# A change to a kernel

A Trainium2 kernel in raw Bass. Each change is traced through the code before it is run; then its result is given, and at the end why.

## The inputs

From the reference program:

~~~python
D_MODEL = 1024
BATCH = 1
SEQ = 512
DEPTH = 1
MEM_LEN = 256
A_HEADS = 8
A_HEAD_DIM = 64
A_WIDTH = A_HEADS * A_HEAD_DIM
MOBA_BLOCK = 256
MOBA_TOPK = 3
Q_BLOCK = 128
G_HEADS = 4
G_WIDTH = D_MODEL - A_WIDTH
G_HEAD_V = G_WIDTH // G_HEADS
G_KEY_WIDTH = G_WIDTH // 2
G_HEAD_K = G_KEY_WIDTH // G_HEADS
G_GATE_RANK = 16
G_GATE_NORM = 16.0
G_CHUNK = 64
MIX_WIDTH = A_WIDTH + G_WIDTH
IN_SPLITS = (A_WIDTH, A_WIDTH, A_WIDTH, G_KEY_WIDTH, G_KEY_WIDTH, G_WIDTH, G_GATE_RANK, G_WIDTH)
IN_COLS = 3 * A_WIDTH + 2 * G_KEY_WIDTH + G_WIDTH + G_GATE_RANK + G_WIDTH
X_HEADS = 4
X_HEAD_DIM = D_MODEL // X_HEADS
D_FF = 4 * D_MODEL
RP_BUCKETS = 32
RP_MAX_DIST = 128
EPS = 1e-6
GMLP_WIDTH = 512
GMLP_GROUPS = 4
GMLP_GROUP_DIM = GMLP_WIDTH // GMLP_GROUPS
CHUNK = 128
ATTN_PATTERNS = ((128, 1), (512, 4), (2048, 16))
N_ATTN_GROUPS = len(ATTN_PATTERNS)
HEADS_PER_GROUP = 4
HEAD_DIM = 128
ATTN_GROUP_WIDTH = HEADS_PER_GROUP * HEAD_DIM
ROPE_DIM = HEAD_DIM // 4
def setup_inputs(seed=0):
    out = dict(first_inputs(seed))
    for name, value in second_inputs(seed + 1).items():
        if name != "x":
            out[name + "_2"] = value
    return out
def setup_inputs(seed=0):
    import zlib
    import numpy as np
    out = dict(_drawn_inputs(seed))
    spreads = {}
    factors = {'norm_xattn': 8.0,
     'norm_mem': 6.001,
     'b_gate_2': 8.0,
     'ln_v_bias_2': 5.854,
     'norm_mlp': 3.855}
    for name, (base, spread) in spreads.items():
        noise = np.random.default_rng([zlib.crc32(name.encode()), seed]).standard_normal(out[name].shape)
        drawn = base * np.exp(spread * noise) if base else spread * noise
        out[name] = __import__('jax').numpy.asarray(drawn.astype(out[name].dtype))
    for name, factor in factors.items():
        out[name] = (out[name] * factor).astype(out[name].dtype)
    return out
~~~

## The kernel

This version passes the check below. Parts that the changes do not touch are left out, as marked.

~~~python
import math
from contextlib import ExitStack
from itertools import chain
import numpy as np
import concourse.bass as bass
from concourse import mybir
F32 = mybir.dt.float32
F32R = mybir.dt.float32r
I32 = mybir.dt.int32
ACT = mybir.ActivationFunctionType
ALU = mybir.AluOpType
AX = mybir.AxisListType
P = 128
T = 512
TT = T // P
D = 1024
KC = D // P
M = 256
MT = M // P
A_HEADS, A_DIM = 8, 64
G_HEADS, G_DK, G_DV, G_RANK = 4, 64, 128, 16
# ... lines 22 to 25 left out
B_HEADS, B_DIM = 4, 128
PATTERNS = 3
RADIUS = 64
ROPE_DIM = 32
ROPE_THETA = 500000.0
EPS = 1e-6
MASKED = -1e30
RP_BUCKETS, RP_MAX_DIST = 32, 128
LEVELS = (64, 32, 16, 8, 4, 2, 1)
# ... lines 35 to 76 left out
GOES_ON = (2, 4, 5, 6)
class Unit:
    def __init__(self, n, slot, source, load):
        self.n, self.slot, self.source, self.load = n, slot, source, load
class Step:
# ... lines 82 to 88 stand in the diff
        self.rows, self.half, self.bank, self.blk, self.mid = rows, half, bank, blk, mid
        self.first, self.splits = first, splits
        self.ready, self.qk_ready, self.after = ready, qk_ready, after
        self.tiles, self.gains, self.chunks, self.row, self.row_n = tiles, gains, chunks, row, row_n
        self.of = of
        self.fused = fused
        self.units, self.tiles_free, self.held = units, tiles_free, held
        self.roped, self.packed, self.rstd, self.xn, self.hi, self.xrows, self.smax, self.merged = (
            roped, packed, rstd, xn, hi, xrows, smax, merged)
        self.part, self.sum_a, self.sq = part, sum_a, sq
# ... lines 99 to 104 stand in the diff
class Schedule:
    def __init__(self):
        self.items, self.body, self.open = [], None, []
        self.fills, self.counts = [0] * 8, {}
        self.group, self.loaded = 0, []
# ... lines 110 to 112 left out
        self.mine, self.coming = [], [self.unit(("first", t)) for t in range(4)]
# ... lines 114 to 126 left out
        self.counts[name] = c[0] + n
# ... lines 128 to 130 left out
    def add(self, kind, banks=(), counts=(), **more):
        fields = dict(more)
        for name, n in dict(counts).items():
            fields[name] = self.count(name, n)
        st = Step(kind, list(banks), [self.fill(b) for b in banks], **fields)
        (self.items if self.body is None else self.body).append(st)
        return st
# ... lines 138 to 150 left out
    def units_of(self, g):
        out, first = [], self.n_units
# ... lines 153 to 185 left out
        self.before = (list(self.fills), dict(self.counts), self.group, self.n_units, self.n_raw, self.n_down)
        self.again = [u.slot for u in self.coming]
    def end_loop(self):
        fills, counts, group, n_units, n_raw, n_down = self.before
# ... lines 190 to 211 left out
        self.slot = (self.again[-1] + 1) % 8
        self.items.append((self.turns, self.body))
        self.loads.append((self.turns, self.body_loads))
        self.body, self.open = None, []
    def gemm(self, *args, **more):
# ... lines 217 to 223 stand in the diff
        self.coming = self.units_of(g + 1) if g + 1 < len(GROUPS) else []
        if self.body is not None and self.group == self.before[2] + 4:
            for u, slot in zip(self.coming, self.again):
                u.slot = slot
        steps = halves * banks
        free = [] if g == 0 else [(b, self.fills_of(b)) for b in ((3, 5) if pairs else (self.last_bank,))]
        for i in range(steps):
            half, b = divmod(i, banks) if not by_tile else (i % 2, i // 2)
            bank = 2 * (b % 2) + half if by_tile else banks_at[b] if banks_at else b
            if pairs and i == 0 and seven(g + 1) and g + 1 not in self.loaded:
                self.add("tsum", held=self.cell(self.coming[0].load, "down"))
            splits_lo = None
            if by_tile:
                self.early_free = free
                splits = [self.split_of(u, free) for u in (self.coming[0:2] if i == 0 else [])]
                splits_lo = splits[0:1]
            elif out == "mix" and blk == 1:
                self.early_free = free
                splits = [self.split_of(u, free) for u in (self.coming[0:2] if i == 0 else [])]
            elif in_parts:
                self.early_free, splits = free, []
            elif halved:
                splits = [self.split_of(u, free) for u in (self.coming if i == 0 else [])]
            elif out == "kx":
                self.early_free, splits = free, []
            elif out == "va":
                self.early_free = free
                splits = [self.split_of(u, free) for u in (self.coming[i:i + 1] if i < 2 else [])]
            elif pairs:
                at_step = {0: self.coming[0:4], 2: self.coming[4:6], 3: self.coming[6:7]}.get(i, [])
                when = [("tile", self.count("tile_done", 0), (2 if i == 3 else 0) + j) for j in range(2)]
                splits = [self.split_of(u, free if i == 0 else [when[j]]) for j, u in enumerate(at_step)]
            else:
                at_step = [u for j, u in enumerate(self.coming) if (0 if fused else j * steps // 4) == i]
                splits = [self.split_of(u, free) for u in at_step]
            counts = {"up": {"sq": 1}, "mix": {"yg": 1}, "merge": {"hi": 1, "merged": 1}, "rope": {"packed": 1}, "vx": {"hi": 1}}.get(out, {})
            together_at = (i % 2 == 1) if pairs else i == steps - 1
            halves_ready = halved if i == steps - 1 else None
            st = self.add("gemm", [bank], counts, out=out, major=major, src=src, rows=rows, half=half,
                          first=(b == 0), splits=splits, splits_lo=splits_lo, units=[self.placed(u) for u in self.mine],
                          ready=ready if i == (1 if pairs else steps - 1 if fused else 0) else None, bank=bank, nth=b, halved=halves_ready, blk=blk, mid=mid, dst=dst, p=p,
                          after=after, part=self.count("lo_a", 0))
# ... lines 266 to 272 left out
            elif fused or pairs:
                together.append(st)
                st.fused = together if together_at else None
                st.first = i < 2
                if together_at:
                    together = []
                if pairs and i == 3:
                    st.tiles_free = (0, 1, 2)
# ... lines 281 to 286 stand in the diff
        for _ in steps:
            pass
        out, self.items = self.items, out
        return out
    def products(self, dst, first=False, last=False):
# ... lines 292 to 301 left out
        if last:
            sums, held = None, self.count("lo_a", 4)
            self.add("whole", held=held, sq=squared, dst="act")
        else:
            sums = self.add("sums", counts={"sum_a": 4}, sq=squared, held=self.count("lo_a", 0)).sum_a
            held = self.count("lo_a", 7)
        for j in range(7):
            bank = 4 + 2 * (j % 2)
            banks = (bank, bank + 1)
            splits = []
            for u in self.coming:
                after = place.get(u.slot, -1)
# ... lines 314 to 316 left out
            yield self.add("product", banks, n=j, dst=dst, first=first, last=last, splits=splits,
                           units=[self.placed(self.mine[j])], held=held, of=ends, sum_a=sums, sq=squared)
        self.last_bank = bank + 1
def at(count, turn, plus=0):
    value, growth = count
    if turn is None or growth == 0:
        return value + plus
    assert value + plus > 0
    return turn * growth + (value + plus)
SIDE = (4, 5, 6, 7)
CAUSAL = [(i, k) for i in range(TT) for k in range(i + 1)]
BAND = [(n // 2, (n + 1) // 2) for n in range(2 * TT - 1)]
# ... lines 329 to 334 stand in the diff
def make_schedule():
    s = Schedule()
    s.applied, s.scaled_at, s.rstd_at, s.gained = [None] * TT, [None] * TT, {}, {}
    s.turned, s.added = {}, {}
    def go(steps, n):
        for _ in range(n):
            next(steps, None)
    def scale_rms(src, tt, at_):
# ... lines 343 to 345 left out
    def scale_by(src, tt):
        st = s.add("scale", counts={"rstd": 1, "xn": 1}, src=src, n=tt)
        if tt == 0:
            s.scaled = st.xn
    def scale(src, tt, at_):
        scale_rms(src, tt, at_)
        scale_by(src, tt)
    def transposed(tiles, gains, dst, src, of=None):
        chunks = [4, 5, 6, 7, 0, 1, 2, 3] if src == "mix" else list(range(KC))
        st = s.add("turn", range(KC), {"hi": KC}, tiles=tiles, gains=gains, dst=dst, src=src, chunks=chunks,
                   ready=all_out() if src == "mix" else None, of=of)
# ... lines 357 to 371 stand in the diff
    def apply(mode, tt, halves=(0, 1)):
        counts = {"final": {"xn": 1}, "mix": {"xrows": 2}, "last": {}}[mode]
        from_psum = mode == "mix"
        st = s.add("apply", (), counts, mode=mode, n=tt, chunks=halves, rstd=[s.rstd_at[mode, tt], 0],
                   made=None if from_psum else [s.gained[mode, tt], 0], ready=s.gained[mode, tt] if from_psum else None)
        s.applied[tt] = st.xrows
        s.scaled_at[tt] = st.xn
    def again(tt):
        made = [s.counts.get("sq_sum", 0), 0]
        guard(("again", tt), ("sq_sum", made), (tt, tt + 1), EPS)
        st = s.add("again", (), {"rstd": 1, "sq_sum": 2}, n=tt, xrows=s.applied[tt], mean=s.added["again", tt])
        s.rstd_at["again", tt] = st.rstd[0]
    def gain(tt):
        st = s.add("gain", (), {"xn": 2}, n=tt, rstd=[s.rstd_at["again", tt], 0])
# ... lines 386 to 388 left out
        st = s.add("turn2", (b, b + 1), mode=mode, n=tt, xn=s.scaled_at[tt])
        s.turned[tt] = st
        return filled_by(st)
    def turned(tt, sides=(0, 1), lowered_too=True):
# ... lines 393 to 396 left out
    def lowered(tt, sides=(0, 1)):
# ... lines 398 to 400 left out
        for tt in range(TT):
# ... lines 402 to 407 left out
    def filled_by(st):
        return [(b, f, 1) for b, f in zip(st.banks, st.fill)]
    def run_mlp(dst, after_last, last):
        def up(after=None):
            s.gemm("up", "T", "act", pairs=True, dst=dst, after=after)
        def down(first=False):
# ... lines 414 to 418 left out
        down(first=True)
        up()
        down()
        s.begin_loop((CHUNKS - 4) // 2)
        for _ in range(2):
            up()
            down()
        s.end_loop()
        up()
# ... lines 428 to 434 stand in the diff
    act_ready = norm("norm_mix", "act", of="opening")
    s.add("start", n=1, splits=[s.split_of(u, []) for u in s.coming[1:4]])
    s.gemm("glaqk", "T", "act", ready=act_ready, fused=True)
    s.add("relbias", (7,))
    qk_ready = ready()
    s.glr = s.add("glr", (4,))
    steps = s.bank_steps("vg", "tok", "act")
# ... lines 442 to 444 left out
    last = len(LEVELS)
    s.levels = {last: s.add("level", SIDE, n=last, qk_ready=qk_ready)}
    go(steps, 4)
    steps = chain(s.bank_steps("rg", "tok", "act"), s.bank_steps("qa", "T", "act"), s.bank_steps("ka", "T", "act"),
                  s.bank_steps("va", "tok", "act", banks_at=(0, 1, 2, 0)))
# ... lines 450 to 472 left out
    for tt in range(MT):
# ... lines 474 to 487 left out
        st = s.add("mem_turn", banks, {"hi": len(chunks)}, chunks=chunks, xn=s.scaled)
# ... lines 489 to 499 left out
    steps = chain(s.bank_steps("kx", "T", "memT", ready=mem_ready, blk=0, banks_at=(0, 1, 0, 1)),
                  s.bank_steps("kx", "T", "memT", blk=1, banks_at=(0, 1, 0, 1)),
                  s.bank_steps("vx", "tok", "memT", banks=2, blk=0), s.bank_steps("vx", "tok", "memT", banks=2, blk=1))
# ... lines 503 to 531 left out
    st = s.add("og_turn", (4, 5, 6, 7), {"hi": 4})
# ... lines 533 to 542 left out
        st = s.add("ca_qk", banks, {"smax": 1, "nmax": 1}, h=h, rstd=x_rstd)
# ... lines 544 to 548 left out
    steps = s.bank_steps("qx", "T", "act", ready=act_ready, blk=0)
# ... lines 550 to 555 left out
    steps = s.bank_steps("qx", "T", "act", blk=1)
# ... lines 557 to 566 left out
    xo = s.ahead(s.bank_steps("add", "tok", "mid", dst="x", blk=0, in_parts=True))
# ... lines 568 to 582 left out
    tile_by_tile(s.bank_steps("add", "tok", "mid", dst="x", blk=1), lambda tt: scale("x", tt, "evac"))
# ... lines 584 to 586 left out
    roped = [None]
    def project(p, halved=None, of=None):
        for dst in ("q", "k"):
# ... lines 590 to 593 left out
        for tt in range(TT):
# ... lines 595 to 610 left out
        of = []
# ... lines 612 to 628 left out
        steps = project(p + 1) if p + 1 < PATTERNS else s.bank_steps("v", "tok", "act")
# ... lines 630 to 653 left out
    steps = s.bank_steps("gate", "T", "act", blk=0)
    go(steps, 4)
    s.add("ybsum", ready=attended)
    steps = s.bank_steps("gate", "T", "act", blk=1)
# ... lines 658 to 670 left out
    first = list(s.bank_steps("mix", "tok", "act", ready=merged_ready, blk=0))
    guard("mix", ("sq_mix", first[-1].yg), (4, 8), EPS)
    steps, turned_at = s.bank_steps("mix", "tok", "act", blk=1), []
    for tt in range(TT):
        st = next(steps)
# ... lines 676 to 688 left out
        else:
            s.add("split", splits=[s.split_of(s.coming[3], s.early_free)])
    next(steps, None)
    of = []
    s.add("half", of=of, ready=turned_at[0] + turned_at[1], banks_of=(0, 2))
    turned_at.append(turn2("mix", 3))
    turned(3)
# ... lines 696 to 713 stand in the diff
    s = make_schedule()
    with ExitStack() as ctx:
        def sem(name):
            return ctx.enter_context(nc.semaphore(name))
        slab_bytes = 212800 + 8 * 1024
# ... lines 719 to 749 left out
        row = const("row", [D])
        eps = const("eps", [1])
        sumsq = const("sumsq", [16])
        lnv = const("lnv", [16])
        rstd = const("rstd", [16])
# ... lines 755 to 762 left out
        nmax = const("nmax", [A_HEADS, TT])
# ... lines 764 to 823 left out
        sq = place("sq", "v", [4, T])
# ... lines 825 to 855 left out
        gained = {"final": y, "mix": h_tok, "last": h_tok}
        psum = ctx.enter_context(nc.psum_tensor("banks", [P, 8, 512], F32))
        bias_dram = nc.dram_tensor("bias_dram", [A_HEADS, REL], F32).ap()
        skew_dram = nc.dram_tensor("skew_dram", [A_HEADS, P, REL], F32).ap()
        stat_dram = nc.dram_tensor("stat_dram", [PATTERNS, T, B_HEADS * 2], F32).ap()
        share_dram = nc.dram_tensor("share_dram", [PATTERNS, T * B_HEADS], F32).ap()
        bank_done = [sem(f"bank_done{b}") for b in range(8)]
        bank_free = [sem(f"bank_free{b}") for b in range(8)]
# ... lines 864 to 872 left out
        hi_a, lo_a, sum_a = sem("hi_a"), sem("lo_a"), sem("sum_a")
# ... lines 874 to 887 left out
        smax, shares_made, row_scored = sem("smax"), sem("shares_made"), sem("row_scored")
# ... lines 889 to 892 left out
        packed, roped = sem("packed"), sem("roped")
# ... lines 894 to 900 left out
        merged = sem("merged")
        stored = sem("stored")
        yb_first = sem("yb_first")
        xg_first, xg_last = sem("xg_first"), sem("xg_last")
        row2_in, row3_in = sem("row2_in"), sem("row3_in")
        out_made = sem("out_made")
        sq_mix, sq_sum, mean_made = sem("sq_mix"), sem("sq_sum"), sem("mean_made")
# ... lines 908 to 983 left out
        def _(sp):
# ... lines 985 to 988 left out
            sp.dma_start(cols[:], a["cols"]).then_inc(cols_in, 16)
            for t in range(4):
                sp.dma_start(w_first[:, t, :], a["weights"][t]).then_inc(first_in[t], 16)
            def load(kind, slot, tile, free, turn):
                wait(sp, lo_w, at(free, turn))
                t = at(tile, turn)
                src = a["weights"][t] if isinstance(t, int) else a["weights"][bass.ds(t, 1)].rearrange("o p w -> p (o w)")
                if kind == "raw":
                    sp.dma_start(w_raw[:, slot, :], src).then_inc(raw_in[slot], 16)
                else:
                    sp.dma_start(w_down[:, slot, :], src).then_inc(down_in[slot], 16)
            n = 0
            while n < len(s.loads):
# ... lines 1002 to 1013 left out
                if s.loads[n][0] == "raw" and turns > 2:
                    with sp.Fori(0, turns) as turn:
                        for kind, slot, tile, free in s.loads[n:n + RAW]:
                            load(kind, slot, [tile[0], RAW], [free[0], RAW], turn)
                    n += RAW * turns
# ... lines 1019 to 1030 stand in the diff
                pe.matmul(out_ap, lhs[0], rhs[0], start=start, stop=False, skip_group_check=goes_on)
                pe.matmul(out_ap, lhs[0], rhs[1], start=False, stop=False, skip_group_check=goes_on)
                return pe.matmul(out_ap, lhs[1], rhs[0], start=False, stop=stop, skip_group_check=goes_on)
            def warm(n):
                pe.wait_ge(pad_made, 2)
# ... lines 1036 to 1039 left out
            def gemm(st, turn):
# ... lines 1041 to 1049 left out
                for k in range(st.rows):
                    tile = k // 2 + st.half * (st.rows // 2)
                    if (st.first or st.fused) and k % 2 == 0:
                        pe.wait_ge(lo_w, at(st.units[tile][0], turn, 1))
                    if st.rows == 4 and st.out == "add" and st.first and st.half == 0 and k == 0:
                        pe.wait_ge(lo_a, at(st.part, turn))
                    if st.ready is not None:
                        wait_ready(pe, st.ready[k:k + 1], turn)
                    for one in st.fused or (st,):
# ... lines 1059 to 1061 left out
                        if k == st.rows - 1:
                            mm.then_inc(bank_done[one.bank], 1)
                    if k % 2 == 1 and tile in st.tiles_free:
                        mm.then_inc(tile_done, 1)
            def contract(st, k, tile, tokens=None):
# ... lines 1067 to 1075 left out
                w = [x_[:, slot, (k % 2) * 512:(k % 2) * 512 + 512] for x_ in (w_hi, w_lo)]
                start, stop = k == 0, k == st.rows - 1
                if st.major == "T":
                    lhs, wide = [x_[:, n * P:n * P + P] for x_ in w], M if st.src == "memT" else T
                    if tokens is not None:
                        return product(psum[:, b, tokens], lhs, [x_[:, tokens] for x_ in act], start, stop)
                    return product(psum[:, b, 0:wide], lhs, act, start, stop)
                if st.out == "v2" and st.p > 0:
# ... lines 1084 to 1090 stand in the diff
                for st in steps:
                    if h == 0:
                        begin(st.bank, st.fill[0], turn)
                    for k in (2 * h, 2 * h + 1):
                        mm = contract(st, k, h)
                    if h == 3:
                        mm.then_inc(bank_done[st.bank], 1)
            def half_of(steps, side, ready, turn):
                tokens = slice(2 * P * side, 2 * P * side + 2 * P)
                wait_ready(pe, ready, turn)
                for st in steps:
                    if side == 0:
                        begin(st.bank, st.fill[0], turn)
                    for k in range(st.rows):
                        if side == 0 and st.nth == 0 and k % 2 == 0:
                            pe.wait_ge(lo_w, at(st.units[k // 2][0], turn, 1))
# ... lines 1107 to 1111 left out
            def handle(st, turn):
# ... lines 1113 to 1117 left out
                elif k == "half":
                    first, end = st.banks_of
                    half_of(st.of[first:end], 0, st.ready, turn)
                elif k == "turn2":
                    src = h_tok if st.mode == "final" else y
# ... lines 1123 to 1385 left out
        def _(act):
            step = [0]
            def then(ins):
                step[0] += 1
                ins.then_inc(act_step, 1)
                act.wait_ge(act_step, step[0])
# ... lines 1392 to 1412 left out
            def gemm(st, turn):
# ... lines 1414 to 1453 left out
                elif st.out == "gate":
# ... lines 1455 to 1459 left out
                    act.activation(gate[st.blk][:, b, :], psum[:, b, :], ACT.Sigmoid,
                                   bias=col("b_gate_2", 4 * st.blk + b)).then_inc(bank_free[b], 1)
# ... lines 1462 to 1466 left out
            def handle(st, turn):
# ... lines 1468 to 1477 left out
                elif k == "product":
# ... lines 1479 to 1481 left out
                    act.wait_ge(sq_made, at(st.sq, turn))
# ... lines 1483 to 1487 left out
                elif k == "whole":
                    act.wait_ge(sq_made, at(st.sq, turn))
                    act.wait_ge(lo_a, at(st.held, turn))
                    for c in range(4):
                        act.activation(act_hi[:, c, :], sq[:, c, :], ACT.Copy).then_inc(hi_a, 1)
                elif k == "split":
                    split(st, turn)
                elif k == "parts":
                    act.wait_ge(sq_made, at(st.sq, turn))
                    for j in range(7):
                        part_hi(st, j, turn)
                elif k == "scale_rms":
                    src, junk = (mem, memn) if st.src == "mem" else (x, y)
# ... lines 1501 to 1506 left out
                        wait_ready(act, st.ready[tt:tt + 1], turn)
                    then(act.activation(junk[:, tt, :], src[:, tt, :], ACT.Square, accum_out=sumsq[:, tt:tt + 1]))
                    rms(slice(tt, tt + 1), D, rstd_made)
                elif k == "rms_x":
                    for tt in range(TT):
# ... lines 1512 to 1519 stand in the diff
                        if st.half == 1:
                            wait_ready(act, st.ready, turn)
                            act.activation(waste[:, 1, :], x[:, tt, :], ACT.Square, scale=D ** -0.5, accum_out=sumsq[:, tt:tt + 1])
                        act.wait_ge((xg_first, xg_last)[st.half], at(st.made, turn, 1))
                    act.activation(waste[:, 0, part], y[:, tt, part], ACT.Square, scale=D ** -0.5, accum_out=halves[st.half]
                                   ).then_inc(sq_sum, 1)
                    act.wait_ge(sq_sum, at(st.sq_sum, turn, 1))
                elif k == "moments":
                    tt = st.n
                    one = lambda t_, n: t_[:, n + tt:n + tt + 1]
                    if st.mode == "mix":
                        act.wait_ge(sq_mix, at(st.yg, turn, 1))
                    act.wait_ge(mean_made, at(st.mean, turn, 1))
                    first = one(sumsq, 4)
# ... lines 1534 to 1540 stand in the diff
                    act.activation(rstd[:, 4:8], lnv[:, 4:8], ACT.Exp, scale=-0.5).then_inc(rstd_made, 1)
                elif k == "again":
                    tt = st.n
                    halves = [sumsq[:, tt:tt + 1], sumsq[:, 12 + tt:13 + tt]]
                    for half in range(2):
                        act.wait_ge(x_rows, at(st.xrows, turn, half + 1))
                        part = slice(512 * half, 512 * half + 512)
                        act.activation(waste[:, 1, part], x[:, tt, part], ACT.Square, scale=D ** -0.5, accum_out=halves[half]
                                       ).then_inc(sq_sum, 1)
                    act.wait_ge(sq_sum, at(st.sq_sum, turn, 2))
                    act.wait_ge(mean_made, at(st.mean, turn, 1))
                    then(act.activation(lnv[:, 4 + tt:5 + tt], halves[1], ACT.Ln, bias=halves[0]))
                    act.activation(rstd[:, 4 + tt:5 + tt], lnv[:, 4 + tt:5 + tt], ACT.Exp, scale=-0.5).then_inc(rstd_made, 1)
# ... lines 1554 to 1580 left out
                elif k == "farexp":
                    act.wait_ge(cum_made, 2)
                    then(act.activation(q_far[:], cum[:], ACT.Exp, scale=1.0 / G_NORM))
                    last = cum[:].rearrange("q c (t n) -> q c t n", t=TT)[:, :, :, P - 1]
# ... lines 1585 to 1610 left out
                elif k == "sa_qk":
                    for head, i, bank, c0, upto in ((0, 3, 0, 0, 1), (1, 3, 2, 0, 2), (0, 2, 1, 0, 4), (0, 0, 1, 3 * P, 4),
# ... lines 1613 to 1615 left out
                        ins = act.activation(p_a[h % 4][:, n * P:(n + i + 1) * P], psum[:, b, c0:c0 + P * (i + 1)], ACT.Exp,
                                             bias=nmax[:, h, i:i + 1], accum_out=den[:, h, i:i + 1])
# ... lines 1618 to 1640 left out
                elif k == "ca_qk":
                    act.wait_ge(smax, at(st.smax, turn, 1))
                    for tt in range(TT):
                        b = st.banks[tt // 2]
                        ins = act.activation(p_x[st.h][:, tt, :], psum[:, b, tt % 2 * M:tt % 2 * M + M], ACT.Exp,
                                             bias=nmax[:, st.h, tt:tt + 1], scale=rstd[:, tt:tt + 1], accum_out=den[:, st.h, tt:tt + 1])
# ... lines 1647 to 1657 left out
                elif k == "bt_qk":
                    act.wait_ge(smax, at(st.smax, turn, 1))
                    for i in range(TT):
                        if st.p == 0:
                            _, lo, w = BAND_PLACES[i]
# ... lines 1663 to 1665 left out
                        ins = act.activation(p_b(st)[:, p0:p0 + w], psum[:, b, c0:c0 + w], ACT.Exp,
                                             bias=nbias[:, st.h, i:i + 1], scale=B_DIM ** -0.5,
# ... lines 1668 to 1693 left out
        def _(dve):
            step = [0]
            def then(ins):
                step[0] += 1
                ins.then_inc(dve_step, 1)
                dve.wait_ge(dve_step, step[0])
# ... lines 1700 to 1704 left out
            def gemm(st, turn):
# ... lines 1706 to 1711 left out
                if plain is not None and not plain[3]:
                    filled()
                    dve.tensor_scalar(plain[0], plain[1], plain[2], None, ALU.mult).then_inc(bank_free[b], 1)
                elif st.out == "vx":
                    part = slice(512 * st.blk, 512 * st.blk + 512)
                    dve.wait_ge(hi_made, at(st.hi, turn, 1))
                    dve.tensor_tensor(vx_lo[:, b, part], psum[:, b, :], vx_hi[:, b, part], ALU.subtract).then_inc(bank_free[b], 1)
                elif st.out == "rg":
                    dve.wait_ge(sig_made, b + 1)
                    dve.tensor_tensor(sg[:, b, :], psum[:, b, :], sg[:, b, :], ALU.mult).then_inc(bank_free[b], 1)
# ... lines 1722 to 1734 stand in the diff
                    if st.nth == TT - 1:
                        split(st, turn)
                elif st.out == "rope":
                    dve.wait_ge(packed, at(st.packed, turn, 1))
                    dve.tensor_copy(per_pattern(qk_b[st.dst][st.p][:, b, :], st.p), natural(psum[:, b, :], st.p)).then_inc(bank_free[b], 1)
                elif st.out == "mix":
                    dve.wait_ge(row_in, 16 * 4)
                    dve.wait_ge(sq_mix, at(st.yg, turn, 1))
                    cols_of = slice(512 * st.blk, 512 * st.blk + 512)
                    dve.tensor_tensor(h_tok[:, st.nth, cols_of], psum[:, b, :], row[:, cols_of], ALU.mult).then_inc(bank_free[b], 1)
                elif st.out == "bra":
                    filled()
                    g = gate[st.half][:, b, :]
                    dve.tensor_tensor(g, psum[:, b, :], g, ALU.mult).then_inc(bank_free[b], 1)
                elif st.out == "merge":
# ... lines 1750 to 1752 left out
                    dve.tensor_tensor(ga, ga, gb, ALU.add).then_inc(merged, 1)
                    split(st, turn)
                    if (st.half, b) == (1, TT - 1):
                        dve.wait_ge(hi_made, at(st.hi, turn, 1))
# ... lines 1757 to 1763 left out
            def handle(st, turn):
                k = st.kind
                if k == "start":
                    split(st, turn)
                    if st.n == 1:
                        dve.wait_ge(glr_hi, 2)
                        for n in range(2):
                            hi, lo = (slice(k * G_RANK, k * G_RANK + G_RANK) for k in (2 * n, 2 * n + 1))
# ... lines 1772 to 1776 left out
                elif k == "product":
                    dst = {"x": x, "y": y}[st.dst]
# ... lines 1779 to 1781 left out
                    for t, b in enumerate(st.banks):
                        dve.wait_ge(bank_done[b], at(st.fill[t], turn, 1))
                        rows, cols = INTO[st.n]
                        part = dst[:, 2 * rows + t, 512 * cols:512 * cols + 512]
                        if st.first and st.dst == "y" and st.n in OPENS:
                            dve.tensor_copy(part, psum[:, b, :]).then_inc(bank_free[b], 1)
                        else:
                            dve.tensor_tensor(part, psum[:, b, :], part, ALU.add).then_inc(bank_free[b], 1)
# ... lines 1790 to 1794 left out
                elif k == "scale":
                    src, dst = (mem, memn) if st.src == "mem" else (x, y)
                    tt = st.n
                    dve.wait_ge(rstd_made, at(st.rstd, turn, 1))
                    dve.tensor_scalar(dst[:, tt, :], src[:, tt, :], rstd[:, tt:tt + 1], None, ALU.mult).then_inc(xn_made, 1)
                elif k == "square" and st.half == 0 and (st.mode, st.n) == ("last", TT - 1):
                    wait_ready(dve, st.ready, turn)
                    dve.wait_ge(row_in, 16 * st.row_n)
                    dve.wait_ge(xg_first, at(st.made, turn))
                    dve.tensor_tensor(h_tok[:, st.n, 0:512], y[:, st.n, 0:512], row[:, 0:512], ALU.mult).then_inc(xg_first, 1)
                elif k == "square" and st.half == 1:
# ... lines 1806 to 1812 stand in the diff
                    r = rstd[:, tt:tt + 1]
                    dve.wait_ge(rstd_made, at(st.rstd, turn, 1))
                    if st.mode == "mix":
                        wait_ready(dve, st.ready, turn)
                    else:
                        dve.wait_ge(xg_first, at(st.made, turn, 1))
                    if st.mode == "final":
                        dve.wait_ge(row2_in, 16)
                        dve.scalar_tensor_tensor(h_tok[:, tt, :], xg[:, tt, :], r, row2[:], ALU.mult, ALU.mult).then_inc(xn_made, 1)
                    elif st.mode == "mix":
                        dve.wait_ge(x_rows, TT)
                        for half in range(2):
                            part = slice(512 * half, 512 * half + 512)
                            dve.scalar_tensor_tensor(x[:, tt, part], xg[:, tt, part], r, x[:, tt, part], ALU.mult, ALU.add
# ... lines 1827 to 1841 stand in the diff
                    dve.wait_ge(row3_in, 16)
                    for half in range(2):
                        part = slice(512 * half, 512 * half + 512)
                        dve.scalar_tensor_tensor(y[:, tt, part], x[:, tt, part], rstd[:, 4 + tt:5 + tt], row3[:, part], ALU.mult, ALU.mult
                                                 ).then_inc(xn_made, 1)
                elif k == "lowered":
                    g = st.half
                    b = st.of.banks[g]
                    dve.wait_ge(hi_made, at(st.made, turn, 1))
                    part = (slice(None), slice(4 * g, 4 * g + 4), slice(st.n * P, st.n * P + P))
                    dve.tensor_tensor(act_lo[part], psum[:, b, :].rearrange("q (c t) -> q c t", c=4), act_hi[part], ALU.subtract
                                      ).then_inc(bank_free[b], 1)
                elif k == "turn":
                    dve.wait_ge(cols_in, 16)
                    for n_c, c in enumerate(st.chunks):
                        b, n = n_c, P * st.tiles
                        dve.wait_ge(hi_made, at(st.hi, turn, n_c + 1))
# ... lines 1859 to 1864 left out
                elif k == "gate":
# ... lines 1866 to 1873 left out
                    for pair in range(2):
                        for tt in range(TT):
                            part = slice(tt * P, tt * P + P)
# ... lines 1877 to 1883 left out
                elif k == "level":
                    dve.wait_ge(own_clear, 1)
                    dve.wait_ge(const_in, 32)
                    if st.n < len(LEVELS):
                        size = LEVELS[st.n]
                        halves = lambda ap: ap.rearrange("q n (b s l) -> q n b s l", s=2, l=size)[:, :, :, 1, :]
# ... lines 1890 to 1904 left out
                elif k == "fardiff":
                    dve.wait_ge(cum_made, 2)
                    for pair in range(2):
                        for tt in range(TT):
                            part = slice(tt * P, tt * P + P)
# ... lines 1910 to 1919 left out
                elif k == "state":
# ... lines 1921 to 1923 left out
                    for j in range(TT - 1):
                        for pair, b in enumerate(st.banks):
                            for kind in range(2):
# ... lines 1927 to 1930 left out
                                else:
                                    ins = dve.scalar_tensor_tensor(new, state[rows, j - 1, pair, kind, :], decay[rows, pair, j:j + 1], found,
# ... lines 1933 to 1937 left out
                elif k == "glaout":
# ... lines 1939 to 1943 left out
                    for i in range(TT):
# ... lines 1945 to 1947 left out
                        for h in range(G_HEADS):
                            part = sg[:, i, h * P:h * P + P]
                            ins = dve.scalar_tensor_tensor(part, psum[:, SIDE[i], h * P:h * P + P], rstd[:, 4 * i + h:4 * i + h + 1], part,
                                                           ALU.mult, ALU.mult)
                        ins.then_inc(bank_free[SIDE[i]], 1)
                elif k == "mem_turn":
                    for n, c in enumerate(st.chunks):
# ... lines 1955 to 1957 left out
                        ins = dve.scalar_tensor_tensor(mem_lo[:, c, :], psum[:, b, n % 2 * M:n % 2 * M + M], col("norm_mem", c), mem_hi[:, c, :],
# ... lines 1959 to 2020 left out
                elif k == "rope":
# ... lines 2022 to 2028 left out
                    for h in range(B_HEADS):
                        rows = slice(ROPE_DIM * h, ROPE_DIM * h + ROPE_DIM)
                        ins = dve.tensor_tensor(per_pattern(qk_b[st.dst][st.p][0:ROPE_DIM, h, :], st.p), natural(pack[rows, :], st.p),
# ... lines 2032 to 2057 left out
                elif k == "joint":
# ... lines 2059 to 2062 left out
                    for p in range(PATTERNS):
                        ins = dve.tensor_tensor(ex[:, p], least[:], low[:, p], ALU.subtract)
                    ins.then_inc(joint_diff, 1)
                    dve.wait_ge(joint_exp, 1)
                    for p in range(PATTERNS):
                        ins = dve.tensor_tensor(zd[:, p], ex[:, p], d_[:, p], ALU.mult)
# ... lines 2069 to 2072 left out
                    for p in range(PATTERNS):
                        ins = dve.tensor_tensor(share[:, p], ex[:, p], zd[:, 0], ALU.mult)
# ... lines 2075 to 2272 left out
    half = ROPE_DIM // 2
# ... lines 2274 to 2291 left out
    for name, r0, rows, c0, n in GROUPS:
# ... lines 2293 to 2301 left out
    up = inputs["w_gate_up"][0]
# ... lines 2303 to 2320 left out
~~~

## The check

Each version is built for the chip and then run in the instruction-level simulator with its race detector on. The run must end, and the outputs must be finite and agree with the reference within bounds. A version can fail by a data race, a semaphore race, a deadlock, NaN or inf, wrong values, a read of memory that it has not written, or a refusal by the build. The simulator fills memory that was never written with NaN and refuses most reads of bytes that still belong to an earlier tile.

## Change 1, to the kernel above

~~~diff
--- before.py
+++ after.py
@@ -82,7 +82,7 @@
     def __init__(self, kind, banks, fill, *, n=0, h=0, p=None, out=None, major=None, src=None, dst=None, rows=KC,
                  half=0, first=False, splits=(), ready=None, bank=0, blk=0, mid=None,
                  after=None, tiles=TT, gains=(), chunks=(), row=None, row_n=0, qk_ready=None,
-                 of=None, fused=(), units=(), tiles_free=(), held=None, roped=None, packed=None, rstd=None, xn=None, hi=None, xrows=None, smax=None, merged=None, nmax=None, part=None, sum_a=None, sq=None, nth=0, halved=False, mode=None, made=None, splits_lo=None, yg=None, banks_of=(0, TT), mean=None, sq_sum=None, last=False):
+                 of=None, fused=(), units=(), tiles_free=(), held=None, roped=None, packed=None, rstd=None, xn=None, hi=None, xrows=None, smax=None, merged=None, nmax=None, part=None, sum_a=None, sq=None, nth=0, halved=False, mode=None, made=None, splits_lo=None, yg=None, banks_of=(0, TT), mean=None, sq_sum=None, last=False, cols_of=(0, 512), third=None):
         self.kind, self.banks, self.fill = kind, banks, fill
         self.n, self.h, self.p = n, h, p
         self.out, self.major, self.src, self.dst = out, major, src, dst
@@ -99,6 +99,7 @@
         self.nth, self.halved, self.mode, self.made = nth, halved, mode, made
         self.yg, self.banks_of = yg, banks_of
         self.last = last
+        self.cols_of, self.third = cols_of, third
         self.mean, self.sq_sum = mean, sq_sum
         self.nmax = nmax
         self.splits_lo = splits if splits_lo is None else splits_lo
@@ -217,7 +218,7 @@
         for _ in self.bank_steps(*args, **more):
             pass
     def bank_steps(self, out, major, src, rows=KC, banks=4, halves=1, ready=None, blk=0, mid=None, dst=None, p=None,
-             after=None, fused=False, pairs=False, by_tile=False, halved=None, of=None, in_parts=False, banks_at=None):
+             after=None, fused=False, pairs=False, by_tile=False, end_in_two=False, halved=None, of=None, in_parts=False, banks_at=None):
         g, together = self.group, []
         self.group += 1
         self.mine = self.coming
@@ -281,6 +282,11 @@
                     self.count("tile_done", 3)
             if i == steps - 1:
                 self.last_bank = bank
+            if i == steps - 1 and end_in_two:
+                st.cols_of = (0, 256)
+                yield st
+                st = self.add("gemm", [SIDE[0]], out=out, major=major, src=src, rows=rows, half=half, splits=[], units=st.units,
+                              bank=SIDE[0], nth=b, blk=blk, dst=dst, halved=None, cols_of=(256, 512))
             yield st
     def ahead(self, steps):
         out, self.items = self.items, []
@@ -329,6 +335,7 @@
 OWN = [(i, i) for i in range(TT)]
 SCORES = (3, 4, 5, 6, 7)
 SCORE_PLACES = [(0, 3, 0, 0), (1, 3, 2, 0), (0, 2, 1, 0), (1, 2, 3, 0), (0, 1, 4, 0), (1, 0, 3, 3 * P), (0, 0, 1, 3 * P), (1, 1, 4, 2 * P)]
+OUT_PARTS = (slice(0, 512), slice(512, D), slice(512, 768), slice(768, D))
 WINDOW = 2 * P
 BAND_PLACES = [(0, RADIUS, WINDOW - RADIUS), (1, 0, WINDOW), (2, 0, WINDOW), (3, 0, WINDOW - RADIUS)]
 PAIRS = [(j, i) for i in range(TT) for j in range(i)]
@@ -357,15 +364,16 @@
         return [(chunks.index(c), st.fill[chunks.index(c)], 1) for c in range(KC)]
     def norm(gain, dst, tiles=TT, of=None):
         return transposed(tiles, [gain] * KC, dst, s.scaled, of)
-    def square(mode, tt, half, st, row_n):
+    def square(mode, tt, half, st, row_n, third=None):
         made = s.count(("xg_first", "xg_last")[half], 1)
         s.gained[mode, tt] = made[0]
-        sq = s.add("square", counts={"sq_sum": 1}, mode=mode, n=tt, half=half, row_n=row_n, made=made, ready=[(st.bank, st.fill[0], 1)])
+        sq = s.add("square", counts={"sq_sum": 1}, mode=mode, n=tt, half=half, row_n=row_n, made=made, ready=[(st.bank, st.fill[0], 1)],
+                   cols_of=st.cols_of, third=third)
         if half == 1 and (mode, tt) not in s.added:
             guard((mode, tt), ("sq_sum", s.first_half), (4 + tt, 5 + tt), EPS * EPS if mode == "final" else EPS)
         s.first_half = sq.sq_sum
-    def guard(what, of, cols_of, plus):
-        s.added[what] = s.add("guard", counts={"mean": 1}, made=of, chunks=cols_of, half=plus).mean
+    def guard(what, of, cols_of, plus, third=None):
+        s.added[what] = s.add("guard", counts={"mean": 1}, made=of, chunks=cols_of, half=plus, third=third).mean
     def moments(mode, tt, yg=None):
         st = s.add("moments", (), {"rstd": 1}, mode=mode, n=tt, yg=yg, mean=s.added["mix" if mode == "mix" else (mode, tt)])
         s.rstd_at[mode, tt] = st.rstd[0]
@@ -428,7 +436,7 @@
         for st in s.products(dst, last=True):
             pass
         after_last(filled_by(st))
-        last(s.bank_steps("add", "tok", "act", rows=4, halves=2, dst=dst, by_tile=True, after=filled_by(st)))
+        last(s.bank_steps("add", "tok", "act", rows=4, halves=2, dst=dst, by_tile=True, end_in_two=(dst == "y"), after=filled_by(st)))
     for tt in range(TT):
         scale("x", tt, "x")
     s.add("start", n=0, splits=[s.split_of(u, []) for u in s.coming[0:1]])
@@ -696,18 +704,23 @@
     s.add("half", of=of, ready=[], banks_of=(2, 4))
     s.gemm("up", "T", "act", pairs=True, halved=turned_at[2] + turned_at[3], of=of)
     def second_end(steps):
-        for tt in range(TT):
+        for tt in range(TT - 1):
             square("last", tt, 0, next(steps), 5)
             if tt >= 1:
-                apply("last", tt - 1, (0,) if tt == TT - 1 else (0, 1))
-            if tt == TT - 1:
-                guard(("last", tt), ("sq_sum", s.first_half), (4 + tt, 5 + tt), EPS)
+                apply("last", tt - 1)
             square("last", tt, 1, next(steps), 5)
-            if tt == TT - 1:
-                apply("last", tt - 1, (1,))
             moments("last", tt)
+        tt = TT - 1
+        square("last", tt, 0, next(steps), 5)
+        apply("last", tt - 1, (0,))
+        s.added["last", tt] = None
+        square("last", tt, 1, next(steps), 5)
+        guard(("last", tt), ("sq_sum", s.first_half), (4 + tt, 5 + tt), EPS, 8 + tt)
+        square("last", tt, 1, next(steps), 5, 12 + tt)
+        apply("last", tt - 1, (1,))
+        moments("last", tt)
         next(steps, None)
-        apply("last", 3)
+        apply("last", tt, (0, 2, 3))
     run_mlp("y", lambda taken: None, second_end)
     return s
 def two_blocks(nc, a, out):
@@ -1019,12 +1032,11 @@
                 else:
                     load(*s.loads[n], None)
                     n += 1
-            for tt in range(TT):
-                for half in range(2):
-                    cols_of = slice(512 * half, 512 * half + 512)
-                    sp.wait_ge(out_made, 2 * tt + half + 1)
-                    sp.dma_start(out[P * tt:P * tt + P, cols_of], x[:, tt, cols_of]).then_inc(stored, 16)
-            sp.wait_ge(stored, 16 * 2 * TT)
+            pieces = [(tt, n) for tt in range(TT) for n in ((0, 1) if tt < TT - 1 else (0, 2, 3))]
+            for k, (tt, n) in enumerate(pieces):
+                sp.wait_ge(out_made, k + 1)
+                sp.dma_start(out[P * tt:P * tt + P, OUT_PARTS[n]], x[:, tt, OUT_PARTS[n]]).then_inc(stored, 16)
+            sp.wait_ge(stored, 16 * len(pieces))
         @block.tensor
         def _(pe):
             def product(out_ap, lhs, rhs, start, stop, goes_on=False):
@@ -1084,7 +1096,8 @@
                     act = [x_.rearrange("q (m r) -> q r m", r=4)[:, n, :] for x_ in act]
                 else:
                     act = [x_[:, n * P:n * P + P] for x_ in act]
-                return product(psum[:, b, :], act, w, start, stop)
+                part = slice(*st.cols_of)
+                return product(psum[:, b, part], act, [x_[:, part] for x_ in w], start, stop)
             def part_of(steps, h, ready, turn):
                 pe.wait_ge(lo_w, at(steps[0].units[h][0], turn, 1))
                 wait_ready(pe, ready, turn)
@@ -1512,8 +1525,10 @@
                         then(act.activation(waste[:, 0, :], x[:, tt, :], ACT.Square, accum_out=sumsq[:, tt:tt + 1]))
                     rms(slice(0, TT), D, rstd_made)
                 elif k == "square":
-                    tt, part = st.n, slice(512 * st.half, 512 * st.half + 512)
+                    tt, part = st.n, slice(512 * st.half + st.cols_of[0], 512 * st.half + st.cols_of[1])
                     halves = [sumsq[:, 4 + tt:5 + tt], sumsq[:, 8 + tt:9 + tt]]
+                    if st.third is not None:
+                        halves[1] = sumsq[:, st.third:st.third + 1]
                     if st.mode != "final":
                         wait_ready(act, st.ready, turn)
                     else:
@@ -1534,7 +1549,8 @@
                     if st.mode == "final":
                         first = one(sumsq, 12)
                         then(act.activation(first, one(sumsq, 0), ACT.Identity, scale=EPS, bias=one(sumsq, 4)))
-                    then(act.activation(one(lnv, 0), one(sumsq, 8), ACT.Ln, bias=first))
+                    last = one(sumsq, 12 if (st.mode, tt) == ("last", TT - 1) else 8)
+                    then(act.activation(one(lnv, 0), last, ACT.Ln, bias=first))
                     act.activation(one(rstd, 0), one(lnv, 0), ACT.Exp, scale=-0.5).then_inc(rstd_made, 1)
                 elif k == "row2":
                     then(act.activation(lnv[:, 4:8], sumsq[:, 0:4], ACT.Ln, bias=eps[:, 0:1]))
@@ -1722,13 +1738,13 @@
                 elif st.out == "add":
                     filled()
                     dst = {"x": x, "y": y}[st.dst]
-                    col0 = 512 * (st.half if st.rows == 4 else st.blk)
+                    col0, (lo, up) = 512 * (st.half if st.rows == 4 else st.blk), st.cols_of
                     if st.after == "x_back":
                         dve.wait_ge(x_back[st.nth], 16)
                     if st.rows == 4 and (st.nth, st.half) == (0, 0):
                         wait_ready(dve, st.after, turn)
-                    part = dst[:, st.nth, col0:col0 + 512]
-                    dve.tensor_tensor(part, psum[:, b, :], part, ALU.add).then_inc(bank_free[b], 1)
+                    part = dst[:, st.nth, col0 + lo:col0 + up]
+                    dve.tensor_tensor(part, psum[:, b, lo:up], part, ALU.add).then_inc(bank_free[b], 1)
                 elif st.out == "up":
                     dve.wait_ge(bank_free[b], at(st.fill[0], turn, 1))
                     dve.tensor_tensor(sq[:, b, :], sq[:, b, :], sq[:, b, :], ALU.mult).then_inc(sq_made, 1)
@@ -1806,7 +1822,8 @@
                     wait_ready(dve, st.ready, turn)
                     dve.wait_ge(row_in, 16 * st.row_n)
                     src = x if st.mode == "final" else y
-                    dve.tensor_tensor(gained[st.mode][:, st.n, 512:D], src[:, st.n, 512:D], row[:, 512:D], ALU.mult).then_inc(xg_last, 1)
+                    part = slice(512 + st.cols_of[0], 512 + st.cols_of[1])
+                    dve.tensor_tensor(gained[st.mode][:, st.n, part], src[:, st.n, part], row[:, part], ALU.mult).then_inc(xg_last, 1)
                     dve.wait_ge(xg_last, at(st.made, turn, 1))
                 elif k == "apply":
                     tt, xg = st.n, gained[st.mode]
@@ -1827,15 +1844,19 @@
                                                      ).then_inc(x_rows, 1)
                         dve.wait_ge(x_rows, at(st.xrows, turn, 2))
                     else:
-                        for half in st.chunks:
-                            part = slice(512 * half, 512 * half + 512)
+                        for n in st.chunks:
+                            part = OUT_PARTS[n]
                             dve.scalar_tensor_tensor(x[:, tt, part], xg[:, tt, part], r, x[:, tt, part], ALU.mult, ALU.add
                                                      ).then_inc(out_made, 1)
                 elif k == "guard":
                     signal, count = st.made
                     dve.wait_ge({"sq_sum": sq_sum, "sq_mix": sq_mix}[signal], at(count, turn, 1))
                     mean = sumsq[:, st.chunks[0]:st.chunks[1]]
-                    dve.tensor_scalar(mean, mean, st.half, None, ALU.add).then_inc(mean_made, 1)
+                    if st.third is not None:
+                        second = sumsq[:, st.third:st.third + 1]
+                        dve.tensor_scalar(mean, mean, second, st.half, ALU.add, ALU.add).then_inc(mean_made, 1)
+                    else:
+                        dve.tensor_scalar(mean, mean, st.half, None, ALU.add).then_inc(mean_made, 1)
                 elif k == "gain":
                     tt = st.n
                     dve.wait_ge(rstd_made, at(st.rstd, turn, 1))
~~~

### Trace

1. The diff, hunk by hunk.
   - `Step`: new fields `cols_of=(0, 512)` and `third=None`.
   - `bank_steps`: `end_in_two`. At i == steps - 1 the step gets columns (0, 256) and a further gemm step is added on bank `SIDE[0]` = 4 with columns (256, 512).
   - `OUT_PARTS`: four slices of the D columns.
   - `square` and `guard`: carry `cols_of` and `third`.
   - `run_mlp`: `end_in_two=(dst == "y")`.
   - `second_end`: the last tile becomes one first-half square, two second-half squares, a three-operand guard and an apply of pieces (0, 2, 3).
   - SP: nine output DMAs instead of eight, counted on `out_made` and `stored`.
   - PE: `contract` narrows PSUM and weight columns by `cols_of`.
   - ACT: `square` takes `part` and an alternative `sumsq` column; `moments` reads `sumsq` column 12 + tt for ("last", 3).
   - DVE: narrower "add" and "square", `OUT_PARTS` in apply, pointer scalar in guard.

2. Does the generator yield as often as `second_end` calls it? With rows=4, halves=2, banks=4, steps = 8. Seven ordinary yields, then `yield st` inside the new branch, then the final `yield st`: nine. `second_end` takes 2 for each of tiles 0, 1, 2 (six), then three: nine. The closing `next(steps, None)` exhausts it. The first MLP has dst "x" and still yields eight.

3. Bank of the added step. By tile, bank = `2 * (b % 2) + half`; i = 7 gives half 1, b 3, bank 3. The added step uses bank 4, last filled by product j = 6, whose `bank = 4 + 2 * (j % 2)` is 4. `self.add` takes a fresh `self.fill(4)`. The product's reader ends with `.then_inc(bank_free[b], 1)`. The PE line that waits for the bank in `gemm` (1041 to 1049) is left out, but `begin(st.bank, st.fill[0], turn)` in the printed siblings has that form. Both halves have N = 256 in one 2 KiB bank, which fits the one-bank rule in the Trainium skill's "PSUM — Partial Sum Buffer".

4. Weights for the added step. `st.first` is False, so `pe.wait_ge(lo_w, ...)` is skipped. `units=st.units` are those of the half=1 steps, and the i = 1 step (half 1, b = 0, first True) waited on the same PE stream for tiles 2 and 3. No later weight group is printed as overwriting them, since `self.coming` is empty once `g + 1 < len(GROUPS)` fails. In `contract`, the lhs comes from `n * P`; `nth=b` = 3 is kept. `[x_[:, part] for x_ in w]` gives 256 columns against `psum[:, b, part]`, 256 as well. Shapes agree.

5. DVE "add": `col0` = 512, `dst[:, 3, 768:1024]` with `psum[:, 4, 256:512]`; the first piece is 512:768 with `psum[:, 3, 0:256]`. Only written columns are read. `filled()` uses the step's bank and fill. `after` defaults to None, and the `(0, 0)` test does not hold for nth 3. Sound.

6. Sums of squares for tile 3. First half goes to `sumsq[:, 7:8]`, the 512:768 piece to column 11, the 768:1024 piece to column 15 (`third` = 12 + 3, in a 16-wide tensor). The guard waits for `sq_sum` at `s.first_half` + 1, where `first_half` was set by the second square. ACT waits on `sq_sum` after each square, so columns 7 and 11 are both complete. The guard writes 7 = 7 + 11 + EPS while ACT may write 15: different bytes. `moments` waits on `mean_made`, then takes Ln of column 15 with bias column 7. All pieces are included once. Column 15's older use in "again" was read under `then`, which waits.

7. Guard operands: `dve.tensor_scalar(mean, mean, second, st.half, ALU.add, ALU.add)`. One [P, 1] SBUF pointer and one immediate, fp32, same start partition. The Vector pages of the Trainium skill allow a scalar to be either kind. The automatic guard in `square` is suppressed because `s.added["last", 3] = None` makes the key present, and the explicit guard overwrites it before `moments` reads it.

8. Output counting: applies for tiles 0, 1, 2 add 6 (tile 2 split as (0,) and (1,)), tile 3 adds 3. SP waits 1 to 9 in the same order: (2,0), (2,1), (3,0), (3,2), (3,3). `stored` reaches 16 × 9. That matches, provided every apply runs.

9. Does the final apply's wait get met? In `square`: `made = s.count(("xg_first", "xg_last")[half], 1)` then `s.gained[mode, tt] = made[0]`, unconditionally, for either half. So the second-half call overwrites the number stored by the first half. `apply` passes `made=[s.gained[mode, tt], 0]`, and DVE does `dve.wait_ge(xg_first, at(st.made, turn, 1))`. A count of `xg_last` is thus used as a threshold on `xg_first`. That is harmless while both halves are squared once per tile.

10. Numbers. Let k be the index of tile 3 on `xg_first`; with one pair per tile for "final" and "last", k = 7.
    - First-half square: made 7; DVE waits `xg_first` ≥ 7 and increments it to 8.
    - Square of 512:768: `xg_last` made 7, `gained` = 7.
    - Square of 768:1024: `xg_last` made 8, `gained` = 8.
    - `apply("last", 3, (0, 2, 3))`: made [8, 0], `at` gives 8 + 1 = 9, so DVE waits `xg_first` ≥ 9.
    The highest value of `xg_first` is 8.

11. Might something later raise it? The only printed increment for tile 3 is the DVE line `.then_inc(xg_first, 1)` for half == 0, already spent. No square follows the apply. The "final" square calls and the other engine's first-half code are left out. The threshold works without them if the two counts run level, as the old apply needed: had `xg_first` trailed, the earlier version would have waited for ever; a lead of one would leave the old wait too weak to cover its tile. The earlier tiles are unaffected: tile 2 has gained 6 and waits for 7.

12. Consequence: DVE halts before `out_made` goes past 6, SP waits for 7, and the end is never reached. The other waits of the added steps (`xg_last` at made + 1 = 9 after the second piece's multiply) are met, since that semaphore truly receives nine.

13. Weighing. Columns, banks, statistics and DMA counts fit together. The certain fault is the ninth count of `xg_last` used as a wait on `xg_first`, which is on every schedule and is met before any bad value could leave. The residual doubt is the unseen pairing in "final". The forecast is that the version stops in a deadlock at the last apply.

Verdict before the run: it deadlocks (chance of passing: 7 in 100).

### Result

The version deadlocked.

~~~text
DeadlockException: Deadlock detected!
simulate(): machine quiescent with 8 timeline(s) still parked — deadlock:
  The program has branches, so an instruction said to be still to come may never run.
  Core 0: DVE is stuck at I-13881 (TensorScalarPtr, kernel.py:1849): xg_first (Sem202) is 8 and must be >= 9. Everything found on this core that adds to it has run; DVE I-13858 (TensorTensor, kernel.py:1820) is the last in program order.
  Core 0: PE is stuck at I-14545 (EventSemaphore, just after kernel.py:1045): barrier_Pool_Activation_PE_DVE_SP_release (Sem97) is 0 and must be >= 1. PL I-14552 (EventSemaphore) would add 4, but comes 1 instruction after I-14551, where PL is stuck.
  Core 0: PL is stuck at I-14551 (EventSemaphore, just after kernel.py:2219): barrier_Pool_Activation_PE_DVE_SP_gather (Sem96) is 2 and must be >= 4. SP I-14548 (Drain, just after kernel.py:1038) would add 1, but comes 4 instructions after I-715, where SP is stuck; 1 more instruction would add to it.
  Core 0: ACT is stuck at I-14543 (EventSemaphore, just after kernel.py:1554): barrier_Pool_Activation_PE_DVE_SP_release (Sem97) is 0 and must be >= 1. PL I-14552 (EventSemaphore) would add 4, but comes 1 instruction after I-14551, where PL is stuck.
  Core 0: SP is stuck at I-715 (DMACopy, kernel.py:1038): out_made (Sem206) is 6 and must be >= 7. DVE I-13881 (TensorScalarPtr, kernel.py:1849) would add 1, but DVE is stuck at it; 2 more
~~~

## Trying a fix

Steps 9 and 10 found this: `xg_first` is 8 and must be >= 9 because the third `square` stores `xg_last` count 8 in `s.gained`. SP's `out_made` at 6 of 7 follows. Only half 0 should record the `xg_first` threshold; the other printed counts need no change.

~~~diff
--- before.py
+++ after.py
@@ -367,5 +367,6 @@
     def square(mode, tt, half, st, row_n, third=None):
         made = s.count(("xg_first", "xg_last")[half], 1)
-        s.gained[mode, tt] = made[0]
+        if half == 0:
+            s.gained[mode, tt] = made[0]
         sq = s.add("square", counts={"sq_sum": 1}, mode=mode, n=tt, half=half, row_n=row_n, made=made, ready=[(st.bank, st.fill[0], 1)],
                    cols_of=st.cols_of, third=third)
~~~

The half-0 call stores 7, so the last apply waits for `xg_first` >= 8, which the message shows reached. DVE then adds three to `out_made`, and SP can issue its last three DMAs. The new risk is that the left-out "final" calls make no half-0 square before their apply, though the guard's use of `s.first_half` makes that unlikely. A race or wrong values in the newly reached tail could also have been hidden; the statistics and column ranges look consistent. Chance of passing: 92 in 100.

The patched version passed the check.

The run confirms that the last apply now gets its count and that nothing the deadlock hid fails the check; the patched version was not run on a chip. The patch cures the fault and gives up no part of the change. The forecast's view of the left-out "final" calls was a guess; the build and run raised nothing against it. Another place to mend is the apply's `made=`, which could take the first-half count under a name of its own.

## Why change 1 failed

A count is good as a threshold on the semaphore it was reserved on, and on another only while the two counts run level. `square` reserves on either of two, while the "last" apply waits on the first-half one alone. Before the change each of these tiles squared both halves once, so the two counts ran level.

For the "last" tiles the second half needs no count in `gained`: `dve.wait_ge(xg_last, at(st.made, turn, 1))` guards it on the same engine.

By the code, a chip would hang as well, since no increment remains; the Trainium skill's "Debugging Trainium Hangs" lists unsatisfiable semaphore waits as a cause (not run).

The trace in hindsight. Steps 9 and 10 decided it, and they hold. Step 8's six pieces before tile 3 fit the message too. Step 10 assumed one pair per tile for "final" and "last", and step 11 noted that the "final" calls are left out; the printed value of `xg_first` settles that doubt. Step 3 rested on the left-out PE bank wait and step 4 on no later weight group being printed. The trace named no second fault, and the patched version passed the check, so those places raised no objection there.

To carry over. When a change makes one of two paired signals fire an extra time, check every stored count for the semaphore it was taken from and the semaphore it is later waited on; counts that merely ran level stop being interchangeable.
